# A change to a kernel

A Trainium2 kernel in raw Bass. Each change is traced through the code before it is run; then its result is given, and at the end why.

## The inputs

From the reference program:

~~~python
D_MODEL = 1024
BATCH = 1
SEQ = 512
DEPTH = 2
GRID_W = 64
CTX_LEN = 256
N_MIXERS = 4
EPS = 1e-6
ROPE_BASE = 10000.0
FOURIER_GROUPS = 8
DIFF_HEADS = 8
DIFF_HEAD_DIM = 64
DIFF_Q_BLOCK = 128
SSD_D_INNER = 2 * D_MODEL
SSD_HEAD_DIM = 64
SSD_HEADS = SSD_D_INNER // SSD_HEAD_DIM
SSD_STATE = 128
SSD_GROUPS = 8
SSD_CONV = 5
SSD_CONV_DIM = SSD_D_INNER + 2 * SSD_GROUPS * SSD_STATE
SSD_IN_DIM = SSD_D_INNER + SSD_CONV_DIM + 2 * SSD_HEADS
HGRN_HEAD_DIM = 128
HGRN_HEADS = D_MODEL // HGRN_HEAD_DIM
SCAN_CHUNK = 64
PEER_HEADS = 8
PEER_N_KEYS = 128
PEER_EXPERTS = PEER_N_KEYS ** 2
PEER_KEY_DIM = 256
PEER_TOPK = 16
PEER_BLOCK = 128
kernel_name = "hybrid_prefix_dit_fnet_diffattn_ssd_hgrn2_peer"
_drawn_inputs = setup_inputs
def setup_inputs(seed: int = 0) -> dict:
    key = jax.random.key(seed)
    ks = iter(jax.random.split(key, 40))
    D = D_MODEL
    def nrm(shape, scale):
        return jax.random.normal(next(ks), shape, jnp.float32) * scale
    def n_of(kind):
        return len(range(kind, DEPTH, N_MIXERS))
    nA, nB, nC, nD = n_of(0), n_of(1), n_of(2), n_of(3)
    dt0 = jnp.exp(jax.random.uniform(next(ks), (nC, 2, SSD_HEADS), jnp.float32,
                                     math.log(1e-3), math.log(1e-1)))
    return {
        "x": nrm((BATCH, SEQ, D), 1.0),
        "c": nrm((BATCH, D), 1.0),
        "ctx": nrm((BATCH, CTX_LEN, D), 1.0),
        "c_ctx": nrm((D,), 1.0),
        "w_mod": nrm((DEPTH, D, 6 * D), 0.5 * D ** -0.5),
        "b_mod": nrm((DEPTH, 6 * D), 0.02),
        "norm_g": 1.0 + nrm((DEPTH, 2, D), 0.02),
        "four_w_out": nrm((nA, D, D), D ** -0.5),
        "diff_w_in": nrm((nB, D, 3 * D), D ** -0.5),
        "diff_lam": nrm((nB, 4, DIFF_HEAD_DIM), 0.1),
        "diff_norm_g": 1.0 + nrm((nB, 2 * DIFF_HEAD_DIM), 0.02),
        "diff_w_out": nrm((nB, D, D), D ** -0.5),
        "ssd_w_in": nrm((nC, D, SSD_IN_DIM), D ** -0.5),
        "ssd_conv_w": nrm((nC, SSD_CONV, SSD_CONV_DIM), SSD_CONV ** -0.5),
        "ssd_conv_b": nrm((nC, SSD_CONV_DIM), 0.02),
        "ssd_a_log": jnp.log(jax.random.uniform(next(ks), (nC, 2, SSD_HEADS), jnp.float32, 1.0, 16.0)),
        "ssd_dt_bias": dt0 + jnp.log(-jnp.expm1(-dt0)),
        "ssd_d": 1.0 + nrm((nC, SSD_HEADS), 0.1),
        "ssd_norm_g": 1.0 + nrm((nC, SSD_D_INNER), 0.02),
        "ssd_w_out": nrm((nC, SSD_D_INNER, D), SSD_D_INNER ** -0.5),
        "hgrn_w_in": nrm((nD, D, 5 * D), D ** -0.5),
        "hgrn_lb": nrm((DEPTH, D), 0.1),
        "hgrn_norm_g": 1.0 + nrm((nD, D), 0.02),
        "hgrn_w_out": nrm((nD, D, D), D ** -0.5),
        "peer_wq": nrm((DEPTH, D, PEER_HEADS * PEER_KEY_DIM), D ** -0.5),
        "peer_keys": nrm((DEPTH, PEER_HEADS, 2, PEER_N_KEYS, PEER_KEY_DIM // 2), (PEER_KEY_DIM // 2) ** -0.5),
        "peer_u": nrm((DEPTH, PEER_EXPERTS, D), D ** -0.5),
        "peer_v": nrm((DEPTH, PEER_EXPERTS, D), 0.25),
        "final_g": 1.0 + nrm((D,), 0.02),
    }
def setup_inputs(seed=0):
    import zlib
    import numpy as np
    out = dict(_drawn_inputs(seed))
    spreads = {}
    factors = {'norm_g': 5.468, 'diff_lam': 2.69, 'diff_norm_g': 24.586, 'final_g': 7.412}
    for name, (base, spread) in spreads.items():
        noise = np.random.default_rng([zlib.crc32(name.encode()), seed]).standard_normal(out[name].shape)
        drawn = base * np.exp(spread * noise) if base else spread * noise
        out[name] = __import__('jax').numpy.asarray(drawn.astype(out[name].dtype))
    for name, factor in factors.items():
        out[name] = (out[name] * factor).astype(out[name].dtype)
    return out
~~~

## The kernel

This version passes the check below. Parts that the changes do not touch are left out, as marked.

~~~python
import concourse.bass as bass
from concourse import mybir
P = 128
D = 1024
KD = D // P
SEQ, CTX = 512, 256
LT, CT = SEQ // P, CTX // P
NT = LT + CT
GRID_W = 64
GROUPS = 8
HEADS, HEAD_DIM = 8, 64
ROPE_BASE = 10000.0
# ... lines 13 to 23 left out
EARLY = 4
LATE = 12 - EARLY
X_AT = 0
MOD2_AT = 6144
MOD1_AT = 12288
H_AT = 18432
# ... lines 30 to 36 left out
BIAS_AT = 34536
# ... lines 38 to 40 left out
YT_AT = 34536
WOUT_AT = 40680
# ... lines 43 to 84 left out
def build(nc, x, cc, w_mod, b_mod, norm_g, four_w, diff_w_in, diff_lam, diff_g, diff_w_out, peer_wq,
# ... lines 86 to 91 left out
    def at(off, *shape):
        n = 1
        for s in shape:
            n *= s
        v = A[:, off:off + n]
        if len(shape) == 2:
            v = v.rearrange("p (a b) -> p a b", b=shape[1])
        if len(shape) == 3:
            v = v.rearrange("p (a b c) -> p a b c", b=shape[1], c=shape[2])
        return v
    def bank(b, n=512):
        return PS[:, b * 512:b * 512 + n]
# ... lines 104 to 118 left out
    def sem(name):
        if name not in sems:
            sems[name] = nc.alloc_semaphore(name)
        return sems[name]
    def wait(eng, name, value):
        if not (isinstance(value, int) and value <= 0):
            eng.wait_ge(sem(name), value)
    sel = at(SEL_AT, 2 * P)[0:2, :]
    def mod_row(base, kind, stream):
        return at(base + kind * 2 * D + stream * D, D)
    def square_sums(tiles, junk, signal):
# ... lines 130 to 132 left out
        nc.scalar.activation(rstd[:, 0:tiles], ssq[:, 0:tiles], ACT.Sqrt, scale=1.0 / D, bias=eps
                             ).then_inc(sem(signal), 1)
    def modulation(i):
        n = f"m{i}_"
        wm = w_mod[i].rearrange("(k p) n -> p k n", p=P)
        bias = at(BIAS_AT, 2 * D)
        gains = at(NORM_G_AT, D)
        def weights(ch):
            return at(WMOD_AT + 4096 * ch, KD, 512)
# ... lines 142 to 146 left out
        with nc.Block() as block:
            @block.sync
            def _(sp):
                if i == 0:
                    sp.dma_start(c_in, cc).then_inc(sem("c_in"), 16)
                for ch in range(EARLY):
                    sp.dma_start(weights(ch), wm[:, :, ch * 512:(ch + 1) * 512]).then_inc(sem(n + f"w{ch}"), 16)
                    if ch == 1:
                        sp.dma_start(bias[0:2, :], b_mod[i:i + 1, 0:2 * D].to_broadcast([2, 2 * D])
                                     ).then_inc(sem(n + "tables"), 16)
                        sp.dma_start(sel, ident_rows).then_inc(sem(n + "tables"), 16)
                        sp.dma_start(ident_sb, ident).then_inc(sem(n + "tables"), 16)
                        sp.dma_start(gains, norm_g[i:i + 1, 0, :].to_broadcast([P, D])).then_inc(sem(n + "gains"), 16)
                if i == 0:
                    xt = x.rearrange("(t p) d -> p t d", p=P)
                    sp.dma_start(X[:, 0:LT, :], xt[:, 0:LT, :]).then_inc(sem("x_in"), 16)
                    sp.dma_start(X[:, LT:, :], xt[:, LT:, :]).then_inc(sem("x_in"), 16)
                    sp.dma_start(at(DFT_L_AT, 4096), dft_l).then_inc(sem("dft_in"), 16)
                    sp.dma_start(at(DFT_G_AT, 256), dft_g).then_inc(sem("dft_in"), 16)
            @block.tensor
            def _(pe):
                pe.wait_ge(sem("silu"), 1)
                def product(ch):
                    pe.wait_ge(sem(n + f"w{ch}"), 16)
                    for k in range(KD):
                        last = nc.tensor.matmul(bank(ch // 2)[0:2, :], silu_c[:, k, :], weights(ch)[:, k, :],
                                                start=(k == 0), stop=(k == KD - 1))
                    last.then_inc(sem(n + "product"), 1)
                def spread(ch):
                    wait(pe, n + "spread_out", ch - 1)
                    for s in range(2):
                        o = bank(2 + 2 * (ch % 2) + s)
                        if ch % 2:
                            last = nc.tensor.matmul(o, ones, acc(ch, s), start=True, stop=True)
                        else:
                            last = nc.tensor.matmul(o, sel[:, s * P:(s + 1) * P], row(ch), start=True, stop=True)
                    last.then_inc(sem(n + "spread"), 1)
                for ch in range(0, EARLY, 2):
                    product(ch)
                    if ch == 0:
                        pe.wait_ge(sem(n + "tables"), 48)
                    pe.wait_ge(sem(n + "row"), ch // 2 + 1)
                    spread(ch)
                    pe.wait_ge(sem(n + "acc"), ch // 2 + 1)
                    spread(ch + 1)
            @block.vector
            def _(dve):
                if i == 0:
                    nc.vector.memset(eps, EPS).then_inc(sem("eps"), 1)
                nc.vector.memset(ones, 1.0)
                dve.wait_ge(sem("silu"), 1)
                for ch in range(0, EARLY, 2):
                    dve.wait_ge(sem(n + f"w{ch + 1}"), 16)
                    for k in range(KD):
                        for s in range(2):
                            a, c, w = acc(ch + 1, s), silu_c[:, k, s:s + 1], weights(ch + 1)[:, k, :]
                            if k == 0:
                                nc.vector.tensor_scalar(a, w, c, None, ALU.mult)
                            else:
                                nc.vector.scalar_tensor_tensor(out=a, in0=w, scalar=c, in1=a, op0=ALU.mult, op1=ALU.add)
                        dve.drain()
                        if k == KD // 2:
                            dve.wait_ge(sem(n + "tables"), 48)
                            dve.wait_ge(sem(n + "product"), ch // 2 + 1)
                            nc.vector.tensor_tensor(row(ch), bank(ch // 2)[0:2, :], bias[0:2, ch * 512:(ch + 1) * 512],
                                                    ALU.add).then_inc(sem(n + "row"), 1)
                    for s in range(2):
                        a = acc(ch + 1, s)[0:1, :]
                        last = nc.vector.tensor_tensor(a, a, bias[0:1, (ch + 1) * 512:(ch + 2) * 512], ALU.add)
                    last.then_inc(sem(n + "acc"), 1)
                dve.wait_ge(sem(n + "rms"), 1)
                nc.vector.reciprocal(rstd[:, 0:NT], rstd[:, 0:NT])
                dve.wait_ge(sem(n + "gains"), 16)
                for half in range(2):
                    dve.wait_ge(sem(n + "spread_out"), EARLY - 1 + half)
                    for s in range(2):
                        v = mod_row(MOD1_AT, 1, s)[:, half * 512:(half + 1) * 512]
                        nc.vector.scalar_tensor_tensor(out=v, in0=v, scalar=1.0, in1=gains[:, half * 512:(half + 1) * 512],
                                                       op0=ALU.add, op1=ALU.mult)
            @block.scalar
            def _(act):
                def spread_out(ch):
                    act.wait_ge(sem(n + "spread"), ch + 1)
                    for s in range(2):
                        last = nc.scalar.copy(at(MOD1_AT + ch // 2 * 2 * D + s * D + ch % 2 * 512, 512),
                                              bank(2 + 2 * (ch % 2) + s))
                    last.then_inc(sem(n + "spread_out"), 1)
                if i == 0:
                    act.wait_ge(sem("c_in"), 16)
                    nc.scalar.activation(silu_c.rearrange("p k s -> p (k s)"), c_in, ACT.Silu
                                         ).then_inc(sem("silu"), 1)
                    act.wait_ge(sem("eps"), 1)
                else:
                    square_sums(NT, at(H_AT, D), n + "rms")
                for ch in range(EARLY):
                    spread_out(ch)
                    if i == 0 and ch == 2:
                        act.wait_ge(sem("x_in"), 32)
                        square_sums(NT, at(H_AT, D), n + "rms")
    ident_rows = rope[1]
    rope_t = rope[0]
    def late_streams(i):
        return 2 if i == 0 else 1
# ... lines 250 to 256 stand in the diff
    def late_ones(i):
# ... lines 258 to 276 stand in the diff
        w = late_weights(i, q)
        dve.wait_ge(sem(n + f"w{q % 2}"), 16 * (q // 2 + 1))
        if q % 2 == 0:
            wait(dve, n + "spread", j - 1)
        for k in range(KD // 2):
            for s in range(late_streams(i)):
                a, c = late_acc(i, j, s), silu_c[:, k0 + k, s:s + 1]
                if k0 + k == 0:
                    last = nc.vector.tensor_scalar(a, w[:, k, :], c, None, ALU.mult)
                else:
                    last = nc.vector.scalar_tensor_tensor(out=a, in0=w[:, k, :], scalar=c, in1=a,
                                                          op0=ALU.mult, op1=ALU.add)
            if k < KD // 2 - 1:
                dve.drain()
        last.then_inc(sem(n + "used"), 1)
        last = dve.drain()
        if q % 2:
            last.then_inc(sem(n + "sum"), 1)
    def late_spread(pe, i, j):
        n = f"m{i}_late_"
# ... lines 297 to 303 stand in the diff
        ch = EARLY + j
        if j == 0:
# ... lines 306 to 312 stand in the diff
            for s in range(late_streams(i)):
                nc.vector.scalar_tensor_tensor(out=late_place(ch, s), in0=late_place(ch, s), scalar=1.0,
                                               in1=late_gain(i)[:, ch % 2 * 512:(ch % 2 + 1) * 512],
                                               op0=ALU.add, op1=ALU.mult)
    def fourier_layer():
        H = at(H_AT, NT, D)
        dftL = at(DFT_L_AT, 2, LT, 512)
        dftC = at(DFT_C_AT, 2, CT, 256)
        dftG = at(DFT_G_AT, 2, P)
        wout = at(WOUT_AT, KD, D)
        YT = at(YT_AT, GROUPS, SEQ + CTX)
        res = at(RES_AT, D)
        def chan_out(act, g):
            act.wait_ge(sem("f_chan"), g + 1)
            nc.scalar.copy(YT[:, g, 0:SEQ], bank(3))
            nc.scalar.copy(YT[:, g, SEQ:], bank(4, 256)).then_inc(sem("f_chan_out"), 1)
        with nc.Block() as block:
            @block.sync
# ... lines 331 to 340 stand in the diff
                    act.wait_ge(sem("f_token"), g + 1)
                    wait(act, "f_chan", g - 1)
                    ab = at(AB_AT + 1536 * (g % 2), 2, 768)
                    nc.scalar.copy(ab[:, 0, 0:SEQ], bank(0))
                    nc.scalar.copy(ab[:, 1, 0:SEQ], bank(1))
                    nc.scalar.copy(ab[:, 0, SEQ:], bank(2, 256))
                    nc.scalar.copy(ab[:, 1, SEQ:], bank(7, 256)).then_inc(sem("f_parts"), 1)
                    if g >= 1:
                        chan_out(act, g - 1)
                chan_out(act, GROUPS - 1)
            @block.vector
            def _(dve):
                nc.vector.memset(late_ones(0), 1.0)
                for t in range(NT):
                    s = t // LT
                    nc.vector.scalar_tensor_tensor(out=H[:, t, :], in0=X[:, t, :], scalar=rstd[:, t:t + 1],
                                                   in1=mod_row(MOD1_AT, 1, s), op0=ALU.mult, op1=ALU.mult)
# ... lines 358 to 371 stand in the diff
                    dve.drain()
                    nc.vector.tensor_tensor(X[:, t, :], X[:, t, :], res, ALU.add)
                    dve.drain()
            @block.tensor
            def _(pe):
                def token_transform(g):
                    wait(pe, "f_parts", g)
                    for tab in range(2):
                        for k in range(LT):
                            nc.tensor.matmul(bank(tab), H[:, k, g * P:(g + 1) * P], dftL[:, tab, k, :],
                                             start=(k == 0), stop=(k == LT - 1))
                    if g == 0:
                        pe.wait_ge(sem("f_norm"), NT)
                    for tab in range(2):
                        for k in range(CT):
                            last = nc.tensor.matmul(bank(7 if tab else 2, 256),
                                                    H[:, LT + k, g * P:(g + 1) * P], dftC[:, tab, k, :],
                                                    start=(k == 0), stop=(k == CT - 1))
                    last.then_inc(sem("f_token"), 1)
                def channel_transform(g):
                    pe.wait_ge(sem("f_parts"), g + 1)
                    wait(pe, "f_chan_out", g)
                    ab = at(AB_AT + 1536 * (g % 2), 2, 768)
                    for o, lo, hi in ((bank(3), 0, SEQ), (bank(4, 256), SEQ, SEQ + CTX)):
                        for tab in range(2):
                            last = nc.tensor.matmul(o, dftG[:, tab, :], ab[:, tab, lo:hi],
                                                    start=(tab == 0), stop=(tab == 1))
                    last.then_inc(sem("f_chan"), 1)
                pe.wait_ge(sem("f_norm"), LT)
                pe.wait_ge(sem("dft_in"), 48)
                for g in range(GROUPS):
                    token_transform(g)
                    if g >= 1:
                        channel_transform(g - 1)
# ... lines 406 to 425 stand in the diff
        KT = at(KT_AT, HEADS, SEQ + CTX)
        QT = at(QT_AT, HEADS, SEQ)
        htmp = at(V_AT, 2, D)
        rope_sb = at(ROPE_AT, LT, 2, 64)
        w_in = diff_w_in.rearrange("(k p) n -> p k n", p=P)
        QCH = [(0, LT), (1, LT), (2, NT), (3, NT), (4, NT), (5, NT)]
        STEPS = [(c, t) for c, n in QCH for t in range(n)]
        with nc.Block() as block:
            @block.sync
            def _(sp):
                sp.dma_start(at(ROPE_AT, LT * 128), rope_t).then_inc(sem("rope_in"), 16)
                for c in range(2):
                    sp.dma_start(at(WIN_AT + 4096 * c, KD, 512), w_in[:, :, c * 512:(c + 1) * 512]
                                 ).then_inc(sem(f"win{c}"), 16)
            @block.scalar
            def _(act):
                for t in range(NT):
                    act.wait_ge(sem("a_tr"), t + 1)
                    nc.scalar.copy(at(HT_AT + t * D, D), PS[:, (t % 2) * D:(t % 2 + 1) * D]
                                   ).then_inc(sem("a_tr_out"), 1)
            @block.vector
            def _(dve):
                for t in range(NT):
                    s = t // LT
                    wait(dve, "a_tr", t - 1)
                    nc.vector.scalar_tensor_tensor(out=htmp[:, t % 2, :], in0=X[:, t, :], scalar=rstd[:, t:t + 1],
                                                   in1=mod_row(MOD1_AT, 1, s), op0=ALU.mult, op1=ALU.mult)
                    dve.drain()
                    nc.vector.tensor_tensor(htmp[:, t % 2, :], htmp[:, t % 2, :], mod_row(MOD1_AT, 0, s), ALU.add
                                            ).then_inc(sem("a_norm"), 1)
            @block.tensor
            def _(pe):
                for t in range(NT):
                    pe.wait_ge(sem("a_norm"), t + 1)
                    wait(pe, "a_tr_out", t - 1)
                    for k in range(KD):
                        last = nc.tensor.transpose(PS[:, (t % 2) * D + k * P:(t % 2) * D + (k + 1) * P],
                                                   htmp[:, t % 2, k * P:(k + 1) * P], ident_sb)
                    last.then_inc(sem("a_tr"), 1)
        with nc.Block() as block:
            @block.sync
            def _(sp):
                done = 0
                for c, n in QCH:
                    if c >= 2:
                        sp.wait_ge(sem("p_mm"), done)
                        sp.dma_start(at(WIN_AT + 4096 * (c % 2), KD, 512), w_in[:, :, c * 512:(c + 1) * 512]
                                     ).then_inc(sem(f"win{c % 2}"), 16)
                        done += QCH[c - 1][1]
                    else:
                        done = QCH[0][1]
            @block.tensor
            def _(pe):
                def turn(i):
                    j = i
                    pe.wait_ge(sem("p_rot"), j + 1)
                    wait(pe, "p_turn_out", j - 1)
                    for q in range(4):
                        last = nc.tensor.transpose(bank(2 + j % 2)[:, q * P:(q + 1) * P],
                                                   at(ROT_AT + 512 * (j % 2), 512)[:, q * P:(q + 1) * P], ident_sb)
                    last.then_inc(sem("p_turn"), 1)
                for i, (c, t) in enumerate(STEPS):
                    pe.wait_ge(sem(f"win{c % 2}"), 16 * (c // 2 + 1))
                    wait(pe, "p_read", i - 1)
                    w = at(WIN_AT + 4096 * (c % 2), KD, 512)
                    for k in range(KD):
                        last = nc.tensor.matmul(bank(i % 2), HT[:, t, k, :], w[:, k, :],
                                                start=(k == 0), stop=(k == KD - 1))
                    last.then_inc(sem("p_mm"), 1)
                    if i >= 1 and STEPS[i - 1][0] < 4:
                        turn(i - 1)
                    if i >= 4 and i % 2 == 0 and (i - 4) // 2 < LATE:
                        late_spread(pe, 1, (i - 4) // 2)
            @block.gpsimd
            def _(pool):
                late_load(pool, 1)
            @block.vector
            def _(dve):
                nc.vector.memset(late_ones(1), 1.0)
                dve.wait_ge(sem("rope_in"), 16)
                for i, (c, t) in enumerate(STEPS):
                    if 2 <= i < 2 + 2 * LATE:
                        late_sum(dve, 1, i - 2)
                    if i >= 5 and i % 2 and (i - 5) // 2 < LATE:
                        late_out(dve, 1, (i - 5) // 2)
                    dve.wait_ge(sem("p_mm"), i + 1)
                    src = bank(i % 2)
                    if c >= 4:
                        nc.vector.tensor_copy(V[:, t, (c - 4) * 512:(c - 3) * 512], src).then_inc(sem("p_read"), 1)
                        continue
                    wait(dve, "p_turn", i - 1)
                    rot = at(ROT_AT + 512 * (i % 2), 512)
                    if t >= LT:
                        nc.vector.tensor_copy(rot, src).then_inc(sem("p_read"), 1)
                        nc.vector.drain().then_inc(sem("p_rot"), 1)
                        continue
                    cos = rope_sb[:, t, 0:1, :].to_broadcast([P, 8, 64])
# ... lines 523 to 528 left out
                    for a in range(2):
                        for b in range(2):
                            sb_ = sin[:, a, b, :].unsqueeze(1).to_broadcast([P, 8, 16])
# ... lines 532 to 534 left out
                    nc.vector.tensor_tensor(rot, rot, tmp, ALU.add).then_inc(sem("p_rot"), 1)
                    dve.drain()
            @block.scalar
            def _(act):
                for i, (c, t) in enumerate(STEPS):
# ... lines 540 to 543 left out
                    nc.scalar.copy(dst[:, h0:h0 + 4, t * P:(t + 1) * P],
                                   bank(2 + i % 2).rearrange("p (q n) -> p q n", n=P)).then_inc(sem("p_turn_out"), 1)
        scale = float(HEAD_DIM) ** -0.5
        K = SEQ + CTX
        wo = at(WO_AT, KD, D)
# ... lines 549 to 557 left out
        turn_ps, o_ps = bank(6, HALF * P), bank(7)
# ... lines 559 to 568 left out
        with nc.Block() as block:
            @block.sync
            def _(sp):
                sp.dma_start(lam_in, diff_lam.to_broadcast([P, 256])).then_inc(sem("lam_in"), 16)
                sp.dma_start(subg, diff_g.rearrange("a p -> p a")).then_inc(sem("lam_in"), 16)
                sp.dma_start(wo, diff_w_out.rearrange("(k p) n -> p k n", p=P)).then_inc(sem("wo_in"), 16)
            @block.tensor
            def _(pe):
# ... lines 577 to 595 left out
                def mix(h, first, end):
                    if first == 0:
                        pe.wait_ge(sem("t_turn_out"), 2 * LT * (h + 1))
                        wait(pe, "t_oT", h)
                    for k in range(first, end):
                        mm = nc.tensor.matmul(o_ps, V[:, k, h * P:(h + 1) * P], probT(h)[:, k, :],
                                              start=(k == 0), stop=(k == NT - 1))
                    if end == NT:
# ... lines 604 to 616 left out
                for h in range(HEADS):
                    pe.wait_ge(sem("t_sq"), h + 1)
                    last = nc.tensor.matmul(bank(0)[0:HEADS, :], into_row[:, h, :], SQ(h),
# ... lines 620 to 622 left out
                for h in range(HEADS):
                    wait(pe, "t_onorm", h - 1)
                    nc.tensor.matmul(bank(6 + h % 2), from_row[:, h, :], roots, start=True, stop=True
# ... lines 626 to 628 left out
                for m in range(LT):
                    wait(pe, "t_y_out", m - 1)
                    for half in range(2):
                        for h in range(HEADS):
                            last = nc.tensor.matmul(bank(2 * (m % 2) + half), OT(h)[:, m * P:(m + 1) * P],
                                                    wo[:, h, half * 512:(half + 1) * 512],
# ... lines 635 to 637 left out
            def _(act):
                def exponentials(i):
                    act.wait_ge(sem("t_max"), i + 1)
                    wait(act, "t_diff", i - 1)
                    for c in range(2):
                        last = nc.scalar.activation(prob(i)[:, c, :], score_ps(i)[:, c * K:(c + 1) * K], ACT.Exp,
                                                    scale=scale,
                                                    bias=neg_max[:, 2 * (i % 2) + c:2 * (i % 2) + c + 1],
# ... lines 646 to 668 left out
                nc.scalar.activation(roots, bank(0)[0:HEADS, :], ACT.Sqrt, scale=1.0 / P, bias=eps[0:HEADS, :]
                                     ).then_inc(sem("t_orms"), 1)
            @block.vector
            def _(dve):
# ... lines 673 to 677 left out
                nc.vector.tensor_copy(from_row, ident_sb[0:HEADS, 0:HEADS].unsqueeze(2).to_broadcast([HEADS, HEADS, P]))
                for j in range(2):
                    nc.vector.tensor_tensor_reduce(out=tmp[:, 0:64], in0=lam_in[:, 128 * j:128 * j + 64],
                                                   in1=lam_in[:, 128 * j + 64:128 * j + 128], scale=1.0, scalar=0.0,
                                                   op0=ALU.mult, op1=ALU.add, accum_out=lam[:, j:j + 1])
# ... lines 683 to 687 left out
                nc.vector.tensor_scalar(lam[:, 5:6], lam[:, 4:5], LAM_INIT, None, ALU.add)
# ... lines 689 to 713 left out
                for h in range(HEADS):
                    dve.wait_ge(sem("t_spread"), h + 1)
                    nc.vector.scalar_tensor_tensor(out=OT(h), in0=OT(h), scalar=subg, in1=bank(6 + h % 2),
                                                   op0=ALU.mult, op1=ALU.mult).then_inc(sem("t_onorm"), 1)
                for m in range(LT):
                    dve.wait_ge(sem("t_y"), m + 1)
                    nc.vector.tensor_tensor(tmp, PS[:, D * (m % 2):D * (m % 2 + 1)], mod_row(MOD1_AT, 2, 0), ALU.mult
                                            ).then_inc(sem("t_y_out"), 1)
                    dve.drain()
                    nc.vector.tensor_tensor(X[:, m, :], X[:, m, :], tmp, ALU.add)
                    dve.drain()
    def peer(layer, tiles):
        n_ = f"e{layer}_"
        S = lambda name: sem(n_ + name)
        W = lambda eng, name, value: wait(eng, n_ + name, value)
        def wait_apart(eng, name, value):
            W(eng, name, value)
            if not isinstance(value, int):
                eng.sem_inc(sem("seen"), 1)
        hcur, hnext = at(HCUR_AT, D), at(HNEXT_AT, D)
        hT = at(PHT_AT, KD, P)
# ... lines 735 to 740 left out
        wq = at(WQ_AT, KD * 2048)
# ... lines 742 to 749 left out
        part = small[:, 176:208]
# ... lines 751 to 764 left out
        acc, q_ps, qT_ps, s_ps = PS[:, 0:D], bank(2, 256), bank(3, 256), bank(4, 256)
        hT_ps = PS[:, 5 * 512:5 * 512 + D]
        def q_product(pe, r, head):
            W(pe, "wq", head * 16 + 16)
            for k in range(KD):
                last = nc.tensor.matmul(q_ps, hT[:, k, :], wq[:, ds(head * 256 + k * 2048, 256)],
                                        start=(k == 0), stop=(k == KD - 1))
# ... lines 772 to 807 left out
        def top_pairs(dve, r):
            nc.vector.tensor_tensor(cand.rearrange("p (a b) -> p a b", b=TOPK),
                                    top[:, 0:16].unsqueeze(2).to_broadcast([P, TOPK, TOPK]),
                                    top[:, 16:32].unsqueeze(1).to_broadcast([P, TOPK, TOPK]), ALU.add)
# ... lines 812 to 823 left out
        def expert_numbers(dve, r):
# ... lines 825 to 831 left out
            nc.vector.tensor_tensor(g3, rank.unsqueeze(2).to_broadcast([P, 32, TOPK]),
                                    iota_sb.unsqueeze(1).to_broadcast([P, 32, TOPK]), ALU.is_equal)
            dve.drain()
            for c in range(2):
                nc.vector.tensor_tensor(g3[:, 16 * c:16 * c + 16, :], g3[:, 16 * c:16 * c + 16, :],
                                        top_f[:, 16 * c:16 * c + 16].unsqueeze(1).to_broadcast([P, TOPK, TOPK]),
                                        ALU.mult)
            dve.drain()
            nc.vector.reduce_sum(part, g3, AX.X)
            dve.drain()
            W(dve, "idx_taken", r)
            nc.vector.scalar_tensor_tensor(out=idx_f, in0=part[:, 0:16], scalar=float(N_KEYS), in1=part[:, 16:32],
                                           op0=ALU.mult, op1=ALU.add).then_inc(S("idx"), 1)
# ... lines 845 to 849 left out
        def pe_unit(pe, u, next_head, route, first=None):
            if route:
                if first is not None:
                    turn_h(pe, first)
                    W(pe, "hT_out", first + 1)
                q_product(pe, u + 1, next_head)
            for b in range(BATCHES):
                W(pe, "diag", u * BATCHES + b + 1)
                for j in range(BATCH):
                    s = (b * BATCH + j) % SLOTS
                    for half in range(2):
                        last = nc.tensor.matmul(acc[:, half * 512:(half + 1) * 512], diag[:, s, :],
                                                ring[:, s, D + half * 512:D + (half + 1) * 512],
                                                start=False, stop=False, skip_group_check=True)
# ... lines 864 to 868 left out
        def act_unit(act, u, route, first=None):
            if route and first is not None:
                copy_h(act, first)
# ... lines 872 to 881 left out
        def dve_unit(dve, u, route):
# ... lines 883 to 891 left out
            for b in range(BATCHES):
                for j in range(b * BATCH, (b + 1) * BATCH):
                    W(dve, f"landed{j % SLOTS}", u * 32 + 16 * (j // SLOTS + 1))
                    last = nc.vector.tensor_tensor_reduce(out=ring[:, j % SLOTS, 0:D], in0=ring[:, j % SLOTS, 0:D], in1=hcur, scale=1.0,
                                                          scalar=0.0, op0=ALU.mult, op1=ALU.add,
# ... lines 897 to 922 left out
        def mod_of(t, kind):
            return A[:, ds((t // LT) * D + (MOD2_AT + kind * 2 * D), D)]
        def norm_act(act, t):
# ... lines 926 to 928 left out
            nc.scalar.activation(r1, s1, ACT.Sqrt, scale=1.0 / D, bias=eps).then_inc(S("rms"), 1)
        def norm_dve(dve, t):
# ... lines 931 to 936 left out
            nc.vector.tensor_tensor(hnext, hnext, mod_of(t, 0), ALU.add).then_inc(S("hnext"), 1)
        def turn_h(pe, t):
            W(pe, "hnext", t + 1)
            for k in range(KD):
# ... lines 941 to 948 left out
        def clear_acc(pe, t, last=False):
            if not last:
                W(pe, "acc_free", t + 1)
            for half in range(2):
                mm = nc.tensor.matmul(acc[:, half * 512:(half + 1) * 512], pid, zero.to_broadcast([P, 512]),
                                      start=not last, stop=last, skip_group_check=True)
            return mm
        def pe_tile(pe, t, route):
# ... lines 957 to 959 left out
            pe_unit(pe, t * PEER_HEADS + PEER_HEADS - 1, 0, route, first=t + 1)
            clear_acc(pe, t, last=True).then_inc(S("acc"), 1)
        def act_tile(act, t, route):
# ... lines 963 to 966 left out
            act_unit(act, t * PEER_HEADS + PEER_HEADS - 1, route, first=t + 1)
        def dve_tile(dve, t, route):
# ... lines 969 to 979 left out
            nc.vector.tensor_tensor(x_tile(t), x_tile(t), hnext, ALU.add).then_inc(S("x_out"), 1)
        with nc.Block() as block:
            @block.sync
            def _(sp):
                sp.dma_start(pid, ident).then_inc(S("tables"), 16)
                sp.dma_start(iota_sb, iota).then_inc(S("tables"), 16)
                sp.dma_start(keys, keys_t[layer]).then_inc(S("keys"), 16)
                for h in range(PEER_HEADS):
                    W(sp, "wq", 16 * h)
                    sp.dma_start(wq.rearrange("p (k n) -> p k n", k=KD)[:, :, h * 256:(h + 1) * 256],
# ... lines 990 to 1035 left out
    def last_norm():
        g = at(H_AT, D)
        y = at(H_AT + D, LT, D)
        with nc.Block() as block:
            @block.sync
            def _(sp):
                sp.dma_start(g, final_g.to_broadcast([P, D])).then_inc(sem("final_g_in"), 16)
                for t in range(LT):
                    sp.wait_ge(sem("l_done"), t + 1)
                    sp.dma_start(out[t * P:(t + 1) * P, :], y[:, t, :]).then_inc(sem("stored"), 16)
                sp.wait_ge(sem("stored"), 16 * LT)
# ... lines 1047 to 1065 left out
def kernel(**inputs):
# ... lines 1067 to 1073 left out
    def token_table(n):
        t = np.stack(dft(n, n, 1.0 / np.sqrt(n * (D // GROUPS))))
# ... lines 1076 to 1088 left out
    arrays = {
        "x": np.concatenate([g["x"][0], g["ctx"][0]], 0),
        "cc": np.stack([g["c"][0], g["c_ctx"]], 1).reshape(KD, P, 2).transpose(1, 0, 2).reshape(P, 2 * KD),
        "w_mod": g["w_mod"], "b_mod": g["b_mod"], "norm_g": g["norm_g"], "four_w": g["four_w_out"][0],
# ... lines 1093 to 1103 left out
    t = {k: nc.dram_tensor(k, v.shape, mybir.dt.from_np(v.dtype), kind="ExternalInput").ap() for k, v in arrays.items()}
    out = nc.dram_tensor("out", (SEQ, D), mybir.dt.float32, kind="ExternalOutput").ap()
    build(nc, t["x"], t["cc"], t["w_mod"], t["b_mod"], t["norm_g"], t["four_w"], t["diff_w_in"], t["diff_lam"],
# ... lines 1107 to 1110 left out
~~~

## The check

Each version is built for the chip and then run in the instruction-level simulator with its race detector on. The run must end, and the outputs must be finite and agree with the reference within bounds. A version can fail by a data race, a semaphore race, a deadlock, NaN or inf, wrong values, a read of memory that it has not written, or a refusal by the build. The simulator fills memory that was never written with NaN and refuses most reads of bytes that still belong to an earlier tile. The race detector takes semaphore waits and drains, with what follows from them, as order. Queue order serves between TensorE's matmuls and transposes, except in the row-tile case below; on another engine it does not order a compute instruction's write after an earlier compute instruction's read, whatever the distance. It also counts as data races, when nothing orders them, two engines on one PSUM bank and 32-partition quadrant, reads included; two matmuls from different row tiles of one tiling mode into one bank and quadrant; and two Pool instructions in which different Q7 cores both read or both write the same 16 partitions, the cores being counted from each operand's start partition. A wait on an engine's compute instruction covers its earlier compute instructions. Most reads of SBUF or PSUM bytes last written under another tensor's name are refused, padding included.

## Change 1, to the kernel above

~~~diff
--- before.py
+++ after.py
@@ -250,7 +250,12 @@
     def late_place(ch, s):
         kind, half = ch // 2, ch % 2
         return at((MOD1_AT if kind < 3 else MOD2_AT) + (kind % 3) * 2 * D + s * D + half * 512, 512)
+    BESIDE = LATE - 2
+    def late_bank(i, j, s):
+        return bank((3 if i == 0 and j >= BESIDE else 5) + s)
     def late_weights(i, q):
+        if i == 0 and q >= 2 * BESIDE:
+            return at(H_AT + 2048 * (q % 2), KD // 2, 512)
         return at((LATE_W0_AT if i == 0 else LATE_W1_AT) + 2048 * (q % 2), KD // 2, 512)
     def late_acc(i, j, s):
         return at(((LATE_A0_AT, LATE_B0_AT) if i == 0 else (LATE_A1_AT, LATE_A1_AT + 512))[j % 2] + 512 * s, 512)
@@ -258,19 +263,21 @@
         return at(LATE_ONES0_AT if i == 0 else LATE_ONES1_AT, P)
     def late_gain(i):
         return at(LATE_G0_AT if i == 0 else LATE_G1_AT, D)
-    def late_load(eng, i):
+    def late_load(eng, i, first=0, end=2 * LATE):
         n = f"m{i}_late_"
-        eng.dma_start(late_gain(i), norm_g[i:i + 1, 1, :].to_broadcast([P, D])).then_inc(sem(n + "bias"), 16)
-        for kind in range(2, 6):
-            for s in range(late_streams(i)):
-                eng.dma_start(at((MOD1_AT if kind < 3 else MOD2_AT) + (kind % 3) * 2 * D + s * D, D),
-                              b_mod[i:i + 1, kind * D:(kind + 1) * D].to_broadcast([P, D])
-                              ).then_inc(sem(n + "bias"), 16)
-        for q in range(2 * LATE):
+        for q in range(first, end):
             ch, k0 = EARLY + q // 2, q % 2 * (KD // 2)
             wait(eng, n + "used", q - 1)
             eng.dma_start(late_weights(i, q), w_mod[i].rearrange("(k p) n -> p k n", p=P)[
                 :, k0:k0 + KD // 2, ch * 512:(ch + 1) * 512]).then_inc(sem(n + f"w{q % 2}"), 16)
+            if q != 1:
+                continue
+            eng.dma_start(late_gain(i), norm_g[i:i + 1, 1, :].to_broadcast([P, D])).then_inc(sem(n + "bias"), 16)
+            for kind in range(2, 6):
+                for s in range(late_streams(i)):
+                    eng.dma_start(at((MOD1_AT if kind < 3 else MOD2_AT) + (kind % 3) * 2 * D + s * D, D),
+                                  b_mod[i:i + 1, kind * D:(kind + 1) * D].to_broadcast([P, D])
+                                  ).then_inc(sem(n + "bias"), 16)
     def late_sum(dve, i, q):
         n = f"m{i}_late_"
         j, k0 = q // 2, q % 2 * (KD // 2)
@@ -297,7 +304,7 @@
         pe.wait_ge(sem(n + "sum"), j + 1)
         wait(pe, n + "read", j)
         for s in range(late_streams(i)):
-            last = nc.tensor.matmul(bank(5 + s), late_ones(i), late_acc(i, j, s), start=True, stop=True)
+            last = nc.tensor.matmul(late_bank(i, j, s), late_ones(i), late_acc(i, j, s), start=True, stop=True)
         last.then_inc(sem(n + "spread"), 1)
     def late_out(dve, i, j):
         n = f"m{i}_late_"
@@ -306,7 +313,7 @@
             dve.wait_ge(sem(n + "bias"), 16 * (1 + 4 * late_streams(i)))
         dve.wait_ge(sem(n + "spread"), j + 1)
         for s in range(late_streams(i)):
-            last = nc.vector.tensor_tensor(late_place(ch, s), late_place(ch, s), bank(5 + s), ALU.add)
+            last = nc.vector.tensor_tensor(late_place(ch, s), late_place(ch, s), late_bank(i, j, s), ALU.add)
         last.then_inc(sem(n + "read"), 1)
         if ch // 2 == 4:
             dve.drain()
@@ -331,10 +338,13 @@
             def _(sp):
                 sp.dma_start(at(DFT_C_AT, 1024), dft_c).then_inc(sem("dft_in"), 16)
                 four = four_w.rearrange("(k p) n -> p k n", p=P)
+                late_load(sp, 0, 0, 2 * BESIDE)
                 sp.dma_start(wout[:, 0:KD // 2, :], four[:, 0:KD // 2, :]).then_inc(sem("wout_in"), 16)
-                late_load(sp, 0)
-                sp.wait_ge(sem("m0_late_used"), 2 * LATE)
+                sp.wait_ge(sem("m0_late_used"), 2 * BESIDE)
+                sp.wait_ge(sem("wout_in"), 16)
                 sp.dma_start(wout[:, KD // 2:, :], four[:, KD // 2:, :]).then_inc(sem("wout_in"), 16)
+                sp.wait_ge(sem("f_token"), GROUPS)
+                late_load(sp, 0, 2 * BESIDE)
             @block.scalar
             def _(act):
                 for g in range(GROUPS):
@@ -358,14 +368,19 @@
                     dve.drain()
                     nc.vector.tensor_tensor(H[:, t, :], H[:, t, :], mod_row(MOD1_AT, 0, s), ALU.add
                                             ).then_inc(sem("f_norm"), 1)
-                for j in range(LATE):
+                for j in range(BESIDE):
                     late_sum(dve, 0, 2 * j)
                     if j >= 1:
                         late_out(dve, 0, j - 1)
                     late_sum(dve, 0, 2 * j + 1)
-                late_out(dve, 0, LATE - 1)
+                late_out(dve, 0, BESIDE - 1)
                 dve.drain()
                 for t in range(NT):
+                    if t < 2:
+                        late_sum(dve, 0, 2 * (BESIDE + t))
+                        late_sum(dve, 0, 2 * (BESIDE + t) + 1)
+                    if t in (2, 4):
+                        late_out(dve, 0, BESIDE + t // 2 - 1)
                     dve.wait_ge(sem("f_out"), t + 1)
                     nc.vector.tensor_tensor(res, PS[:, 512 * (5 if t % 2 else 0):][:, 0:D],
                                             mod_row(MOD1_AT, 2, t // LT), ALU.mult).then_inc(sem("f_out_read"), 1)
@@ -406,20 +421,24 @@
                     if g >= 2:
                         late_spread(pe, 0, g - 2)
                 channel_transform(GROUPS - 1)
-                late_spread(pe, 0, LATE - 2)
-                late_spread(pe, 0, LATE - 1)
-                pe.wait_ge(sem("wout_in"), 32)
-                pe.wait_ge(sem("m0_late_read"), LATE)
+                pe.wait_ge(sem("wout_in"), 16)
                 pe.wait_ge(sem("f_chan_out"), GROUPS)
                 for t in range(NT):
                     wait(pe, "f_out_read", t - 1)
                     b = 5 if t % 2 else 0
-                    for half in range(2):
-                        for k in range(KD):
-                            last = nc.tensor.matmul(bank(b + half), YT[:, k, t * P:(t + 1) * P],
-                                                    wout[:, k, half * 512:(half + 1) * 512],
-                                                    start=(k == 0), stop=(k == KD - 1))
+                    if t == 1:
+                        pe.wait_ge(sem("m0_late_read"), BESIDE)
+                    for part in range(2):
+                        if t == 0 and part == 1:
+                            pe.wait_ge(sem("wout_in"), 32)
+                        for half in range(2):
+                            for k in range(part * KD // 2, (part + 1) * KD // 2):
+                                last = nc.tensor.matmul(bank(b + half), YT[:, k, t * P:(t + 1) * P],
+                                                        wout[:, k, half * 512:(half + 1) * 512],
+                                                        start=(k == 0), stop=(k == KD - 1), skip_group_check=True)
                     last.then_inc(sem("f_out"), 1)
+                    if t in (1, 3):
+                        late_spread(pe, 0, BESIDE + t // 2)
     def attention_layer():
         HT = at(HT_AT, NT, KD, P)
         V = at(V_AT, NT, D)
~~~

### Trace

1. Hunks in diff order.
   - `BESIDE = LATE - 2`: LATE is 8, so BESIDE is 6. `late_bank` gives banks 3,4 for i=0, j>=6, else 5,6. `late_weights` moves q>=12 of layer 0 to `H_AT + 2048*(q%2)`.
   - `late_load` gains `first`/`end`; the gain and bias loads move behind q=1.
   - `late_spread` and `late_out` use `late_bank`.
   - sync: late loads 0..11 come first, then wout half 0, waits on used 12 and wout_in 16, wout half 1, a wait on f_token 8, late loads 12..15.
   - vector: six late chunks before the output loop; sums 12..15 at t=0,1; `late_out` 6 and 7 at t=2,4.
   - tensor: the two tail spreads and the waits on wout_in 32 and read 8 go; the output product runs in two K halves; spreads 6 and 7 follow t=1 and t=3.

2. Counts. PE spreads `g - 2` for g=2..7, so j=0..5; then `BESIDE + t // 2` at t=1 gives 6 and at t=3 gives 7. DVE sums are q=0..11, then 12,13 at t=0 and 14,15 at t=1. `BESIDE + t // 2 - 1` gives 6 at t=2 and 7 at t=4. Every chunk is loaded, summed, spread and added once; ch runs 4..11.

3. Are the weights in H written while H is still read? They cover 18432..22528, that is H tiles 0..3. PE reads those in every `token_transform`; its eighth ends with `last.then_inc(sem("f_token"), 1)`. SP has `sp.wait_ge(sem("f_token"), GROUPS)` before load 12, and a wait covers PE's earlier matmuls. DVE's H writes precede PE's read through f_norm (4, then 6), so they are ordered as well. In `fourier_layer`, H appears only in the norm and in `token_transform`.

4. Reuse of the two H slots: load 14 waits `used` >= 13, reached when sum 12 has its last instruction done; load 15 waits 14. Loads 12 and 13 wait 11 and 12, already true. On `w0`, load 12 brings 7*16=112 and `late_sum` waits 16*(12//2+1)=112. Load 14 goes out only after sum 12 has passed that wait, so no two loads share one semaphore in flight. `w1` behaves alike. The 2048 words are all landed, under tensor A, before the read.

5. wout. Half 1 covers 44776..48872. Does it land on late weights in use? Layer 0's old slots are used only for q<=11, and SP waits `m0_late_used` 12. On `wout_in`, SP waits 16 before issuing the second DMA, so PE's wait for 16 can be met by the first DMA alone, and 32 means both. PE's t=0 reads `wout[:, 0..3]` after 16 and `4..7` after 32; later tiles follow in the queue. Half 0 moved later only; its consumer has its wait.

6. Bias and gain order. `if q != 1: continue` lets them through once; the second call (12..15) issues none. `late_out` j=0 waits 16*(1+8)=144 for layer 0 and 16*5=80 for layer 1, the totals issued. SP blocks at q=2 for used 1, after the bias DMAs are issued. On gpsimd for layer 1 the order is the same, and sum 0 at i=2 needs only w0, so neither queue waits on itself.

7. Banks 3,4. ACT reads them in `chan_out`, finishing with f_chan_out 8, which PE awaits before the output loop; spread 6 comes after. Spread 7 has `wait(pe, n + "read", j)` with j=7, so `late_out` 6 has read them. DVE reads them after spread 7 and 8. Which output product touches 3,4? None: b is 0 or 5, giving banks 0,1 or 5,6.

8. Banks 5,6. Spreads 0..5 use them, and the last DVE read is `late_out` 5, raising read to 6. PE at t=1 has `pe.wait_ge(sem("m0_late_read"), BESIDE)` before its first matmul there. At t=0 banks 0,1 were read by ACT until f_parts 8, awaited in `channel_transform(7)`. At t=2, f_out_read 1 covers banks 0,1; at t=3, f_out_read 2 covers 5,6.

9. Accumulation in halves: half 0 k=0..3, half 1 k=0..3, then k=4..7 of each. Two groups are open at once, but in banks b and b+1; the Trainium skill's PSUM page limits a start flag's clearing to its own 2 KiB bank. Each group starts at k=0 and stops at k=7, so the sums are right.

10. Deadlock, tail by hand. DVE t=0: sums 12,13 need SP past used 12, wout_in 16 and f_token 8, none of which needs an output tile. Then f_out 1 needs wout_in 32, issued before load 12. DVE t=1: sum 14 needs spread 6 (done at g=7), then f_out 2. PE t=1 needs read 6, passed by DVE before the loop, then sum 7. DVE t=2 needs spread 7, given after PE t=1. PE t=2 needs f_out_read 1. PE t=3 needs f_out_read 2, sum 8 and read 7, the last raised at the start of DVE t=2. DVE t=4 needs spread 8, after PE t=3. No circle.

11. Accumulator reuse: j=6 writes slot 0, last read by spread 4; `late_sum` waits spread 5. j=7 waits spread 6, covering spread 5. The k-steps are separated by `dve.drain()`, and the final drain carries `sum`.

12. DVE neighbours. `late_out` 6,7 write MOD2 kind 5 (ch 10,11), while the loop reads MOD1 kind 2, written at j=0,1 and drained. Kind 4's gain pass is j=4,5, before `dve.drain()`. The next readers of kind 5 lie in a later block.

13. Now `res` is written at t=0 while accumulators and `late_ones(0)` are still needed until PE t=3. Formerly all spreads had ended. The offsets RES_AT, LATE_A0_AT, LATE_B0_AT and LATE_ONES0_AT are left out, as is any overlap of RES_AT with the reused H; that cannot be settled from the lines. Half 1 of wout formerly waited only for sums, not for spreads, so the accumulators and ones do not lie there.

14. Operands: DVE reads SBUF weights and one PSUM bank, PE reads SBUF and writes PSUM, all fp32 and all legal. BESIDE is defined in the enclosing function before any call.

15. Weighing: no printed line leaves an access unordered. The riskiest new access is the DMA into H, closed by the f_token 8 wait; next is t=1's write of banks 5,6, closed by the read 6 wait. The residue is the unseen offsets of step 13. The forecast is a pass.

Verdict before the run: it passes the check (chance of passing: 84 in 100).

### Result

The version passed the check.

## Why change 1 passed

A near version failed with a semaphore race:

~~~text
SemaphoreRace: PE (I-816) waits for semaphore $121 wout_in >= 16, which can be met by SP (I-256) (incremented it to 16) and also by SP (I-258) (incremented it to 32): on hardware the wait may pass after either.
~~~

From that version to this one:

~~~diff
--- before.py
+++ after.py
@@ -342,4 +342,5 @@
                 sp.dma_start(wout[:, 0:KD // 2, :], four[:, 0:KD // 2, :]).then_inc(sem("wout_in"), 16)
                 sp.wait_ge(sem("m0_late_used"), 2 * BESIDE)
+                sp.wait_ge(sem("wout_in"), 16)
                 sp.dma_start(wout[:, KD // 2:, :], four[:, KD // 2:, :]).then_inc(sem("wout_in"), 16)
                 sp.wait_ge(sem("f_token"), GROUPS)
~~~

The place most easily broken was the pair of `wout` loads, both of which raise `wout_in` by 16. PE now waits twice: `pe.wait_ge(sem("wout_in"), 16)` before the output loop and 32 at t=0, part 1. The first wait means "half 0 has landed" only if the second DMA cannot add to the semaphore before 16 has been reached.

`sp.wait_ge(sem("wout_in"), 16)` on the sync queue ensures that: the second DMA is not issued until the first has raised its full 16. The near version lacks just that line, and the message says that PE's wait for 16 "can be met by" the first SP DMA and also by the second. Its other SP wait, `m0_late_used`, follows DVE's sums and says nothing about the first wout DMA. The deciding rule stands in the message, and the Trainium skill's DMA page gives the ground: engines finish independently, so two DMAs in flight on one semaphore can fill a count before the earlier one has landed.

The other new risk, late weights loaded over H, is held by `sp.wait_ge(sem("f_token"), GROUPS)`, raised after PE's last H read.

On a chip. No chip run of this version is shown, and a pass in the simulator leaves that open.

The trace in hindsight. The forecast was right. Step 5 decided it: it names the SP wait for 16 before the second wout DMA and concludes that PE's 16 can be met by the first alone, which rules out the race of the near version. Steps 3, 8 and 10 close the H, bank 5,6 and deadlock risks; their counts hold on recount. Step 13 rests on the left-out offsets RES_AT, LATE_A0_AT, LATE_B0_AT and LATE_ONES0_AT; the pass settles that doubt for the simulator's race detector.

To carry over. When a single wait for both of two DMAs on one semaphore is split into a wait for the first and a wait for both, check that the second DMA's increment is ordered after the first DMA's full count or after the wait for the first.
